# A change to a kernel

A Trainium2 kernel in Tile for eight cores. Each change is traced through the code before it is run; then its result is given, and at the end why.

## The inputs

From the reference program:

~~~python
D_MODEL = 1024
BATCH = 1
SEQ = 512
DEPTH = 1
D_MIX = D_MODEL
D_ATTN = D_MIX // 2
D_POOL = D_MIX - D_ATTN
HEAD_DIM = 64
ATTN_HEADS = D_ATTN // HEAD_DIM
DILATED_PATTERNS = ((128, 1), (512, 4), (2048, 16))
WBLK = 128
POOL_WINDOWS = (2, 4, 8, 16)
N_POOL_GROUPS = len(POOL_WINDOWS)
POOL_GROUP_DIM = D_POOL // N_POOL_GROUPS
PEER_HEADS = 8
N_KEYS = 128
N_EXPERTS = N_KEYS * N_KEYS
PEER_TOPK = 16
PEER_QDIM = 256
PEER_HALF = PEER_QDIM // 2
TOKEN_CHUNK = 128
EPS = 1e-6
NEG = -1e30
kernel_name = "hymba_dilated_pool_peer_block"
_drawn_inputs = setup_float32
def setup_float32(seed: int = 0) -> dict:
    key = jax.random.key(0)
    ks = jax.random.split(key, 13)
    f32 = jnp.float32
    x = jax.random.normal(ks[0], (BATCH, SEQ, D_MODEL), f32)
    norm_mix = 1.0 + 0.1 * jax.random.normal(ks[1], (DEPTH, D_MODEL), f32)
    w_in = jax.random.normal(ks[2], (DEPTH, D_MODEL, 3 * D_ATTN + D_POOL), f32) * D_MODEL ** -0.5
    w_pool = jax.random.normal(ks[3], (DEPTH, N_POOL_GROUPS, POOL_GROUP_DIM, POOL_GROUP_DIM), f32) * POOL_GROUP_DIM ** -0.5
    pool_scale = 1.0 + 0.1 * jax.random.normal(ks[4], (DEPTH, D_POOL), f32)
    w_out = jax.random.normal(ks[5], (DEPTH, D_MIX, D_MODEL), f32) * D_MIX ** -0.5
    norm_ffn = 1.0 + 0.1 * jax.random.normal(ks[6], (DEPTH, D_MODEL), f32)
    w_query = jax.random.normal(ks[7], (DEPTH, D_MODEL, PEER_HEADS * PEER_QDIM), f32) * D_MODEL ** -0.5
    sub_keys = jax.random.normal(ks[8], (DEPTH, PEER_HEADS, 2, N_KEYS, PEER_HALF), f32) * PEER_HALF ** -0.5
    expert_u = jax.random.normal(ks[9], (DEPTH, N_EXPERTS, D_MODEL), f32) * D_MODEL ** -0.5
    expert_v = jax.random.normal(ks[10], (DEPTH, N_EXPERTS, D_MODEL), f32) * PEER_TOPK ** -0.5
    norm_final = 1.0 + 0.1 * jax.random.normal(ks[11], (D_MODEL,), f32)
    return {"x": x, "norm_mix": norm_mix, "w_in": w_in, "w_pool": w_pool, "pool_scale": pool_scale,
            "w_out": w_out, "norm_ffn": norm_ffn, "w_query": w_query, "sub_keys": sub_keys,
            "expert_u": expert_u, "expert_v": expert_v, "norm_final": norm_final}
def setup_float32(seed=0):
    import zlib
    import numpy as np
    out = dict(_drawn_inputs(seed))
    spreads = {}
    factors = {}
    for name, (base, spread) in spreads.items():
        noise = np.random.default_rng([zlib.crc32(name.encode()), seed]).standard_normal(out[name].shape)
        drawn = base * np.exp(spread * noise) if base else spread * noise
        out[name] = __import__('jax').numpy.asarray(drawn.astype(out[name].dtype))
    for name, factor in factors.items():
        out[name] = (out[name] * factor).astype(out[name].dtype)
    return out
def setup_inputs():
    return {k: jnp.asarray(v).astype(jnp.bfloat16) for k, v in setup_float32(0).items()}
~~~

## The kernel

This version passes the check below.

~~~python
import numpy as np
import ml_dtypes
from concourse import mybir, bass
BF = mybir.dt.bfloat16
F32 = mybir.dt.float32
I32 = mybir.dt.int32
ALU = mybir.AluOpType
ACTF = mybir.ActivationFunctionType
RSQRT = ACTF.Abs_reciprocal_sqrt
AX = mybir.AxisListType
ALL = ("core_a", "core_b", "hbm")
NEG = -1e30
EPS = 1e-6
bf = ml_dtypes.bfloat16
def input_shard_spec():
    return {
        "expert_u": (None, ALL, None),
        "expert_v": (None, ALL, None),
        "w_query": (None, None, ALL),
        "sub_keys": (None, ALL, None, None, None),
    }
def _consts():
    q = np.arange(128)[:, None]
    k = np.arange(128)[None, :]
    def lnc(off):
        d = q - k + 128 * off
        c = ((d >= 0) & (d <= 128)).astype(int) + ((d >= 0) & (d % 4 == 0)) + ((d >= 0) & (d % 16 == 0))
        m = np.where(c > 0, np.log(np.maximum(c, 1)), NEG).astype(np.float32)
        hi = m.astype(bf)
        lo = np.where(c > 0, m - hi.astype(np.float32), 0.0).astype(bf)
        return hi, lo
    m0, m1, m2 = lnc(0), lnc(1), lnc(2)
    mask = np.concatenate([np.concatenate([m2[x], m2[x], m1[x], m0[x]], 1) for x in range(2)], 1)
    ident = np.eye(128, dtype=np.float32).astype(bf)
    p = np.arange(128)
    sel = (p[:, None] % 16 == np.arange(16)[None, :]).astype(np.float32)
    pat = np.concatenate([(p[:, None] // 8) == (p[None, :] // 8), (p[:, None] // 4) == (p[None, 0:64] // 4)], 1) / 1024.0
    code = np.broadcast_to(np.array([a * 16 + b for a, b in _cand()], np.float32), (128, 50))
    cb = np.concatenate([mask.astype(bf), sel.astype(bf), pat.astype(bf), code.astype(bf)], 1)
    bands = np.zeros((8, 128, 272), np.float32)
    inv = np.zeros((8, 64, 129), np.float32)
    for c in range(8):
        w = (2, 4, 8, 16)[c // 2]
        s = np.arange(128)[:, None]
        t = np.arange(128)[None, :]
        band = ((t - s >= 0) & (t - s < w)).astype(np.float32)
        eye = np.eye(128)
        bands[c, :, 0:128] = band - eye * np.minimum(t + 1, w)
        bands[c, :, 128:256] = band - eye * w
        bands[c, :, 256:272] = (t + 128 - s < w)[:, 0:16]
        inv[c, :, 0:128] = 1.0 / np.minimum(np.arange(128) + 1, w)
        inv[c, :, 128] = 1.0 / w
    return ident, cb, bands.astype(bf), inv
def _cand():
    out = [(0, b) for b in range(16)]
    out += [(a, 0) for a in range(1, 16)]
    out += [(1, b) for b in range(1, 8)]
    out += [(2, b) for b in range(1, 5)]
    out += [(3, b) for b in range(1, 4)]
    out += [(4, b) for b in range(1, 3)]
    out += [(a, 1) for a in range(5, 8)]
    return out
def kernel(tc, ins, outs):
    nc = tc.nc
    V, S, P, T = nc.vector, nc.scalar, nc.gpsimd, nc.tensor
    G8 = [list(range(8))]
    id_n, cb_n, bands_n, inv_n = _consts()
    id_d = nc.inline_tensor(id_n, name="c_id")
    cb_d = nc.inline_tensor(cb_n, name="c_bf")
    bands_d = nc.inline_tensor(bands_n, name="c_band")
    inv_d = nc.inline_tensor(inv_n, name="c_inv")
    SYNC = mybir.DependencyInfo(mybir.DependencyClass.Sync, mybir.DependencyReason.DATA)
    stream = []
    def paced(depth, **kw):
        d = nc.sync.dma_start(**kw)
        if len(stream) >= depth:
            tc.add_manual_dep(d.ins, stream[-depth].ins.name, SYNC, reason="pace the weight stream")
        stream.append(d)
        return d
    ET = mybir.EngineType
    with tc.sbuf_pool(name="sb", bufs=1) as sb, tc.psum_pool(name="ps", bufs=1) as ps, \
            tc.manual_schedule(engines={ET.PE, ET.Activation, ET.DVE, ET.Pool, ET.SP}):
        def bank(dt, n, name, tag="b", bufs=5):
            return ps.tile([128, n], dt, name=name, tag=tag, bufs=bufs)
        def after(d, instr):
            tc.add_manual_dep(d.ins, instr.ins.name, SYNC, reason="hold the weight stream")
        x = sb.tile([128, 4, 1024], BF, name="x", tag="t8", bufs=3)
        xv = ins["x"][0].rearrange("(a p) d -> p a d", p=128)
        ident_t = sb.tile([128, 128], BF, name="ident")
        ident = ident_t[:]
        vec = sb.tile([20, 128], BF, name="vec")
        nc.sync.dma_start(out=x[:, 0, :], in_=xv[:, 0, :])
        nc.sync.dma_start(out=ident, in_=id_d[:, :])
        nc.sync.dma_start(out=x[:, 1, :], in_=xv[:, 1, :])
        nc.sync.dma_start(out=vec[0:8], in_=ins["norm_mix"][0].rearrange("(a p) -> a p", p=128))
        for a in (2, 3):
            nc.sync.dma_start(out=x[:, a, :], in_=xv[:, a, :])
        pid = nc.sync.partition_id()
        win = sb.tile([128, 8, 4, 64], BF, name="win", tag="s4")
        wv = ins["w_in"][0].rearrange("(a p) (k c) -> p a k c", p=128, k=4)
        for k in range(4):
            nc.sync.dma_start(out=win[:, :, k, :], in_=wv[:, :, k, bass.ds(pid * 64, 64)])
        cb = sb.tile([128, 1024 + 16 + 192 + 50], BF, name="cb")
        nc.sync.dma_start(out=cb[:], in_=cb_d[:, :])
        bands = sb.tile([128, 272], BF, name="bands", tag="bands", bufs=1)
        inv = sb.tile([128, 129], F32, name="inv", tag="inv", bufs=1)
        xo = sb.tile([64, 1024], BF, name="xo", tag="s2", bufs=4)
        epst = sb.tile([128, 1], F32, name="epst")
        V.memset(epst[:], EPS)
        dummy = sb.tile([128, 1], F32, name="dummy")
        def preload(func):
            S.activation(out=dummy[:], in_=epst[:], func=func)
        preload(RSQRT)
        wrm = sb.tile([128, 512], BF, name="wrm")
        V.memset(wrm[:], 0.0)
        def stir(n):
            pw = bank(F32, 512, "pw")
            for _ in range(n):
                T.matmul(pw[:], wrm[:, 0:128], wrm[:], start=True, stop=True)
        stir(5)
        onesf_t = sb.tile([128, 128], F32, name="onesf")
        V.memset(onesf_t[:], 1.0)
        onesf = onesf_t[:]
        onesb_t = sb.tile([128, 128], BF, name="onesb")
        V.memset(onesb_t[:], 1.0)
        onesb = onesb_t[:]
        qsc = sb.tile([128, 1], F32, name="qsc")
        V.memset(qsc[0:64], 0.125)
        V.memset(qsc[64:128], 1.0)
        kz = sb.tile([128, 512], BF, name="kz", tag="kz", bufs=1)
        V.memset(kz[64:128], 0.0)
        woa, wop = [], []
        wa = []
        for g in range(4):
            w = sb.tile([128, 2, 1024], BF, name="w4", tag="w4", bufs=8)
            if g < 3:
                P.memset(w[64:128], 0.0)
            wa.append(w)
            woa += [w[:, 0, :], w[:, 1, :]]
        wpool = sb.tile([128, 4, 2, 128], BF, name="wpool", tag="wpool", bufs=1)
        P.memset(wpool[0:64], 0.0)
        smalls = [(vec[8:16], ins["norm_ffn"][0].rearrange("(a p) -> a p", p=128)),
                  (vec[16:20], ins["pool_scale"][0].rearrange("(a p) -> a p", p=128)),
                  (bands[:], bands_d[bass.ds(pid, 1), :, :].rearrange("o p f -> (o p) f")),
                  (inv[64:128], inv_d[bass.ds(pid, 1), :, :].rearrange("o p f -> (o p) f"))]
        xov = ins["x"][0].rearrange("(t r j) d -> r t j d", t=4, r=8)
        for t in range(4):
            smalls.append((xo[t * 16:(t + 1) * 16, :], xov[bass.ds(pid, 1), t].rearrange("o j d -> (o j) d")))
        big = [(wa[g][0:64], ins["w_out"][0, g * 128:(g + 1) * 128].rearrange("(r p) d -> p r d", p=64)) for g in range(4)]
        big.append((wpool[64:128], ins["w_pool"][0].rearrange("g (h p) d -> p g h d", h=2)))
        for g in range(2):
            w = sb.tile([128, 2, 1024], BF, name="w4", tag="w4", bufs=8)
            for h in range(2):
                big.append((w[:, h], ins["w_out"][0, 512 + g * 256 + h * 128:640 + g * 256 + h * 128]))
            wop += [w[:, 0, :], w[:, 1, :]]
        for n, (o, i) in enumerate(big):
            paced(3, out=o, in_=i)
            if n < len(smalls):
                nc.sync.dma_start(out=smalls[n][0], in_=smalls[n][1])
        mask = cb[:, 0:1024]
        vecT = sb.tile([128, 20], BF, name="vecT")
        gmix, gffn, pscale = vecT[:, 0:8], vecT[:, 8:16], vecT[:, 16:20]
        ss = sb.tile([128, 4], F32, name="ss")
        rstd = sb.tile([128, 4], F32, name="rstd")
        xT = sb.tile([128, 8, 512], BF, name="xT", tag="t8", bufs=3)
        winb = sb.tile([128, 8, 256], BF, name="winb", tag="g4", bufs=4)
        def fold(E, k):
            E.tensor_tensor(winb[:, :, k * 64:(k + 1) * 64], win[:, :, k, :],
                            gmix.unsqueeze(2).to_broadcast([128, 8, 64]), op=ALU.mult)
        def root(a0, a1):
            S.activation(out=rstd[:, a0:a1], in_=ss[:, a0:a1], func=RSQRT, scale=1.0 / 1024, bias=epst[:])
        for a in range(4):
            pt = ps.tile([128, 8, 128], BF, name="pt", tag="t", bufs=2)
            for k in range(8):
                T.transpose(pt[:, k, :], x[:, a, k * 128:(k + 1) * 128], ident)
            V.tensor_copy(xT[:, :, a * 128:(a + 1) * 128], pt[:])
            sq = sb.tile([128, 1024], BF, name="sq", tag="s2", bufs=4)
            S.activation(out=sq[:], in_=x[:, a, :], func=ACTF.Square, accum_out=ss[:, a:a + 1])
            if a == 0:
                pvec = ps.tile([128, 20], BF, name="pvec", tag="f", bufs=1)
                T.transpose(pvec[:, 0:8], vec[0:8], ident[0:8, 0:8])
                V.tensor_copy(gmix, pvec[:, 0:8])
            if a == 2:
                root(0, 3)
        root(3, 4)
        dg = sb.tile([128, 4, 128], F32, name="dg", tag="s2", bufs=4)
        prb = ps.tile([128, 512], F32, name="prb", tag="f", bufs=1)
        def rowscale(a0, a1):
            for a in range(a0, a1):
                S.mul(dg[:, a, :], ident, rstd[:, a:a + 1])
                T.matmul(prb[:, a * 128:(a + 1) * 128], onesf, dg[:, a, :], start=True, stop=True)
        fold(P, 1)
        fold(V, 0)
        fold(P, 3)
        fold(V, 2)
        P.memset(wa[3][64:128], 0.0)
        stir(2)
        rowscale(0, 4)
        pqk = bank(F32, 512, "pqk")
        for k in range(8):
            T.matmul(pqk[:], winb[:, k, 0:128], xT[:, k, :], start=(k == 0), stop=(k == 7))
        qT = sb.tile([128, 512], BF, name="qT", tag="qT", bufs=1)
        rb = sb.tile([128, 512], F32, name="rb", tag="s2", bufs=4)
        S.copy(rb[:], prb[:])
        preload(ACTF.Exp)
        V.scalar_tensor_tensor(kz[0:64], pqk[64:128, :], 1.0, rb[64:128, :], op0=ALU.mult, op1=ALU.mult)
        for c in (slice(384, 512), slice(0, 384)):
            V.scalar_tensor_tensor(qT[:, c], pqk[:, c], qsc[:], rb[:, c], op0=ALU.mult, op1=ALU.mult)
        ORD = (3, 2, 1, 0)
        psc, mx, den, pe, pn, ptp, pT = [[None] * 4 for _ in range(7)]
        prob = sb.tile([128, 8, 512], BF, name="prob", tag="t8", bufs=3)
        def masks(a):
            n = (a + 1) * 128
            psc[a] = bank(F32, 512, "psc")
            T.matmul(psc[a][:, 0:n], ident, mask[:, 512 - n:512], start=True, stop=False)
            T.matmul(psc[a][:, 0:n], ident, mask[:, 1024 - n:1024], start=False, stop=False)
        def score(a):
            n = (a + 1) * 128
            T.matmul(psc[a][:, 0:n], qT[:, a * 128:(a + 1) * 128], kz[:, 0:n], start=False, stop=True)
        def peak(a):
            n = (a + 1) * 128
            mx[a] = sb.tile([128, 1], F32, name="mx", bufs=4)
            V.tensor_reduce(mx[a][:], psc[a][:, 0:n], axis=AX.X, op=ALU.max, negate=True)
            pe[a] = prob[:, a]
            den[a] = sb.tile([128, 1], F32, name="den", bufs=4)
            S.activation(out=pe[a][:, 0:n], in_=psc[a][:, 0:n], func=ACTF.Exp, bias=mx[a][:], accum_out=den[a][:])
        msend = sb.tile([128, 8, 4, 16], BF, name="msend")
        po = [None] * 4
        sends = []
        def norm(a):
            n = (a + 1) * 128
            pn[a] = prob[:, 4 + a]
            V.reciprocal(den[a][:], den[a][:])
            d = V.tensor_scalar(pn[a][:, 0:n], pe[a][:, 0:n], den[a][:], None, op0=ALU.mult)
            ptp[a] = ps.tile([128, 4, 128], BF, name="ptp", tag="t", bufs=2)
            for b in range(a + 1):
                T.transpose(ptp[a][:, b, :], pn[a][:, b * 128:(b + 1) * 128], ident)
            return d
        def flip(a):
            pT[a] = prob[:, a].rearrange("p (b q) -> p b q", b=4)
            V.tensor_copy(pT[a][:, 0:a + 1, :], ptp[a][:, 0:a + 1, :])
        def windows():
            pwin = ps.tile([128, 4, 128], F32, name="pwin", tag="f", bufs=1)
            T.matmul(pwin[:, 0, :], vz[:, 0, :], bands[:, 0:128], start=True, stop=True)
            for a in range(1, 4):
                T.matmul(pwin[:, a, :], vz[:, a, :], bands[:, 128:256], start=True, stop=False)
                T.matmul(pwin[:, a, 0:16], vz[:, a - 1, :], bands[:, 256:272], start=False, stop=True)
            S.mul(msend[64:128, :, 1:4, :].rearrange("p s a j -> p a s j"),
                  pwin[64:128, 1:4, :].rearrange("p a (s j) -> p a s j", j=16), inv[64:128, 128:129])
            return pwin
        def window0(pwin):
            sends.append(V.tensor_tensor(msend[64:128, :, 0, :], pwin[64:128, 0, :].rearrange("p (s j) -> p s j", j=16),
                                         inv[64:128, 0:128].rearrange("p (s j) -> p s j", j=16), op=ALU.mult))
        def attend(a):
            if a % 2:
                po[a] = bank(F32, 256, "po")
            p_ = po[a | 1][:, a % 2 * 128:a % 2 * 128 + 128]
            for b in range(a + 1):
                T.matmul(p_, vz[:, b, :], pT[a][:, b, :], start=(b == 0), stop=(b == a))
            if a % 2 == 0:
                sends.append(S.copy(msend[0:64, :, a:a + 2, :].rearrange("p s a j -> p a s j"),
                                    po[a | 1][0:64, :].rearrange("p (a s j) -> p a s j", a=2, j=16)))
        vz = sb.tile([128, 4, 128], BF, name="vz")
        pvz = [ps.tile([128, 2, 128], F32, name="pvz", tag="f", bufs=1), None]
        def values(a):
            for k in range(8):
                T.matmul(pvz[a // 2][:, a % 2, :], xT[:, k, a * 128:(a + 1) * 128], winb[:, k, 128:256],
                         start=(k == 0), stop=(k == 7))
        def scale_values(a):
            S.mul(vz[:, a, :], pvz[a // 2][:, a % 2, :], rstd[:, a:a + 1])
        for a in ORD:
            masks(a)
        pvz[1] = ps.tile([128, 2, 128], F32, name="pvz2", tag="b", bufs=5)
        score(3)
        peak(3)
        score(2)
        peak(2)
        values(0)
        values(1)
        scale_values(0)
        scale_values(1)
        score(1)
        score(0)
        values(2)
        values(3)
        norm(3)
        peak(1)
        norm(2)
        scale_values(2)
        scale_values(3)
        peak(0)
        flip(3)
        pwin = windows()
        attend(3)
        norm(1)
        flip(2)
        attend(2)
        norm(0)
        flip(1)
        window0(pwin)
        attend(1)
        flip(0)
        attend(0)
        uv = ins["expert_u"][0].rearrange("(a p) c -> p a c", p=128)
        vv = ins["expert_v"][0].rearrange("(a p) c -> p a c", p=128)
        un = []
        def load_u(g, dep=None):
            u = sb.tile([128, 2, 1024], BF, name="un", tag="un", bufs=3)
            d = paced(2, out=u[:], in_=uv[:, 2 * g:2 * g + 2, :])
            if dep is not None:
                after(d, dep)
            un.append(u)
        u = sb.tile([128, 2, 1024], BF, name="un", tag="un", bufs=3)
        paced(4, out=u[:], in_=uv[:, 0:2, :])
        un.append(u)
        keys = sb.tile([128, 2, 128], BF, name="keys")
        paced(4, out=keys[:], in_=ins["sub_keys"][0, 0].rearrange("p k c -> k p c"))
        wq = sb.tile([128, 8, 256], BF, name="wq")
        wqv = ins["w_query"][0].rearrange("(a p) c -> p a c", p=128)
        paced(3, out=wq[:, 0:4], in_=wqv[:, 0:4])
        after(paced(3, out=wq[:, 4:8], in_=wqv[:, 4:8]), sends[-1])
        load_u(1)
        u34 = sb.tile([128, 4, 1024], BF, name="u34", tag="t8", bufs=3)
        ud = []
        def load_ud(g, u=None, dep=None):
            if u is None:
                u = sb.tile([128, 2, 1024], BF, name="ud", tag="un", bufs=3)[:]
            for q in range(4):
                kw = dict(out=u[32 * q:32 * q + 32].rearrange("p a (e c) -> p (a e) c", e=4),
                          in_=ins["expert_u"][0][g * 256:(g + 1) * 256, q * 256:(q + 1) * 256].rearrange("(a p) c -> p a c", p=32))
                if q == 0:
                    d = paced(2, **kw)
                    if dep is not None:
                        after(d, dep)
                else:
                    d = nc.sync.dma_start(**kw)
                    if q == 3:
                        stream[-1] = d
            ud.append(u)
        load_ud(2)
        load_ud(3, u34[:, 0:2, :])
        keyc_t = sb.tile([128, 128], I32, name="keyc")
        P.iota(keyc_t[:], pattern=[[1, 128]], base=0, channel_multiplier=0)
        keyc = keyc_t[:]
        code_t = sb.tile([128, 50], I32, name="code")
        P.tensor_copy(code_t[:], cb[:, 1232:1282])
        code = code_t[:]
        pat_t = sb.tile([128, 192], F32, name="pat")
        P.tensor_copy(pat_t[:], cb[:, 1040:1232])
        pat = [pat_t[:, 0:128], pat_t[0:64, 128:192]]
        sel_t = sb.tile([128, 4, 16, 4], BF, name="sel")
        P.memset(sel_t[:], 0.0)
        for kk in range(4):
            P.tensor_copy(sel_t[:, kk, :, kk], cb[:, 1024:1040])
        sel = sel_t[:].rearrange("p a j k -> p a (j k)")
        identf = sb.tile([128, 128], F32, name="identf")
        P.tensor_copy(identf[:], ident)
        mrecv = sb.tile([128, 8, 64], BF, name="mrecv")
        hall = [sb.tile([128, 8, 4, 64], BF, name=f"hall{h}") for h in range(2)]
        lrecv = sb.tile([128, 192], BF, name="lrecv")
        gx = [sb.tile([128, 8, 16, 16], BF, name=f"gx{t}") for t in range(4)]
        yrecv = [sb.tile([128, 8, 128], BF, name=f"yr{t}") for t in range(3)]
        ylast = [sb.tile([128, 512], BF, name=f"yl{h}") for h in range(2)]
        frecv = [sb.tile([128, 8, 128], BF, name=f"fr{t}") for t in range(3)]
        frecv.append(sb.tile([64, 8, 256], BF, name="fr3"))
        shared = [mrecv[:], hall[0][:], hall[1][:], lrecv[:]] + [g[:] for g in gx] + [y[:] for y in yrecv + ylast] + [f[:] for f in frecv]
        with tc.collective(replica_groups=G8, shared_outs=shared, sems=17) as cc:
            cc.remote_dma_broadcast_einops(mrecv[:], msend[:].rearrange("p s t j -> p s (t j)"),
                                           remote_sem=cc.sems[0], rearrange="R p S f -> S p R f")
            cc.wait_inc(cc.sems[0], 16, acquire=[mrecv[:]])
            iotab = sb.tile([128, 128, 16], BF, name="iotab")
            P.iota(iotab[:], pattern=[[1, 128], [0, 16]], base=0, channel_multiplier=0, allow_small_or_imprecise_dtypes=True)
            iota16 = sb.tile([128, 16, 16], BF, name="iota16")
            P.iota(iota16[:], pattern=[[1, 16], [0, 16]], base=0, channel_multiplier=0, allow_small_or_imprecise_dtypes=True)
            uT = sb.tile([128, 16, 8, 128], BF, name="uT")
            def prep_u(e, E):
                pu = ps.tile([128, 8, 128], BF, name="pu", tag="t", bufs=2)
                for k in range(8):
                    T.transpose(pu[:, k, :], un[e // 2][:, e % 2, k * 128:(k + 1) * 128], ident)
                if E is V:
                    V.tensor_copy(uT[:, e], pu[:])
                else:
                    S.copy(uT[:, e], pu[:])
            pv2 = ps.tile([128, 20], BF, name="pv2", tag="f", bufs=1)
            T.transpose(pv2[:], vec[:], ident[0:20, 0:20])
            V.tensor_copy(vecT[:, 8:20], pv2[:, 8:20])
            pxo = ps.tile([128, 8, 64], BF, name="pxo", tag="t", bufs=2)
            for k in range(8):
                T.transpose(pxo[:, k, :], xo[:, k * 128:(k + 1) * 128], ident[0:64, 0:64])
            xoT = sb.tile([128, 8, 64], BF, name="xoT")
            V.tensor_copy(xoT[:], pxo[:])
            preload(RSQRT)
            stir(1)
            prep_u(0, S)
            prep_u(1, S)
            pmx = bank(F32, 256, "pmx")
            for g in range(4):
                for h in range(2):
                    T.matmul(pmx[:, g * 64:(g + 1) * 64], wpool[:, g, h, :], mrecv[:, 2 * g + h, :],
                             start=(h == 0), stop=(h == 1))
            mixT = sb.tile([128, 4, 64], BF, name="mixT")
            V.tensor_tensor(mixT[:], pmx[:].rearrange("p (g t) -> p g t", g=4),
                            pscale.unsqueeze(2).to_broadcast([128, 4, 64]), op=ALU.mult)
            x2T = sb.tile([128, 8, 64], F32, name="x2T")
            sqT = sb.tile([128, 8, 64], BF, name="sqT")
            x2g = sb.tile([128, 8, 64], F32, name="x2g", tag="s2", bufs=4)
            for k0, k1 in ((0, 4), (4, 7), (7, 8)):
                px2 = bank(F32, 64 * (k1 - k0), "px2")
                for k in range(k0, k1):
                    o = px2[:, (k - k0) * 64:(k - k0 + 1) * 64]
                    kd = k * 128
                    for r in range(8):
                        T.matmul(o, woa[r][:, kd:kd + 128], mrecv[:, r, :], start=(r == 0), stop=False)
                    for g in range(4):
                        T.matmul(o, wop[g][:, kd:kd + 128], mixT[:, g, :], start=False, stop=(g == 3))
                ks = slice(k0, k1)
                V.tensor_tensor(x2T[:, ks], px2[:].rearrange("p (k t) -> p k t", k=k1 - k0), xoT[:, ks], op=ALU.add)
                S.activation(out=sqT[:, ks], in_=x2T[:, ks], func=ACTF.Square)
                V.tensor_tensor(x2g[:, ks], x2T[:, ks], gffn[:, ks].unsqueeze(2).to_broadcast([128, k1 - k0, 64]), op=ALU.mult)
            pss = bank(F32, 64, "pss")
            for k in range(8):
                T.matmul(pss[:], onesb, sqT[:, k, :], start=(k == 0), stop=(k == 7))
            r2 = sb.tile([128, 64], F32, name="r2")
            S.activation(out=r2[:], in_=pss[:], func=RSQRT, scale=1.0 / 1024, bias=epst[:])
            preload(ACTF.Gelu)
            hfT = sb.tile([128, 8, 64], BF, name="hfT", tag="qT", bufs=1)
            for hf in range(2):
                ks = slice(hf * 4, hf * 4 + 4)
                h_done = V.tensor_tensor(hfT[:, ks], x2g[:, ks], r2[:].unsqueeze(1).to_broadcast([128, 4, 64]), op=ALU.mult)
                cc.remote_dma_broadcast_einops(hall[hf][:].rearrange("p r k t -> p r (k t)"),
                                               hfT[:, ks].rearrange("p k t -> p (k t)"),
                                               remote_sem=cc.sems[1 if hf == 0 else 15], repeat="R p f -> S p R f")
                cc.wait_inc(cc.sems[1 if hf == 0 else 15], 16, acquire=[hall[hf][:]])
            pk = ps.tile([128, 2, 128], BF, name="pk", tag="f", bufs=1)
            for p_ in range(2):
                T.transpose(pk[:, p_, :], keys[:, p_, :], ident)
            keysT = sb.tile([128, 2, 128], BF, name="keysT")
            V.tensor_copy(keysT[:], pk[:])
            for e in range(2, 4):
                prep_u(e, S)
            def flip_u(e):
                V.transpose(out=uT[:, e].rearrange("p k (a c) -> p a k c", a=4),
                            in_=ud[e // 2 - 2][:, e % 2].rearrange("p (a k c) -> p a k c", a=4, k=8))
            for e in range(4, 8):
                flip_u(e)
            x2row = sb.tile([64, 8, 128], F32, name="x2row", tag="s4")
            for h in range(2):
                pxr = bank(F32, 512, "pxr")
                for k in range(4):
                    T.transpose(pxr[0:64, k * 128:(k + 1) * 128], x2T[:, h * 4 + k, :], identf[:])
                S.copy(x2row[:, h * 4:h * 4 + 4, :], pxr[0:64].rearrange("t (k c) -> t k c", k=4))
            load_ud(4, u34[:, 2:4, :], h_done)
            hallp = sb.tile([128, 4, 8, 2, 64], BF, name="hallp", tag="t8", bufs=3)
            for g in range(4):
                for q in range(4):
                    (nc.sync if q % 2 else nc.scalar).dma_start(
                        out=hallp[32 * g:32 * g + 32, q].rearrange("p r h t -> p r (h t)"),
                        in_=hall[g // 2][32 * q:32 * q + 32, :, g % 2 * 2:g % 2 * 2 + 2, :].rearrange("p r h t -> p r (h t)"))
            qr = sb.tile([128, 2, 4, 128], BF, name="qr", tag="s2", bufs=4)
            for p_ in range(2):
                pq = bank(F32, 512, "pq")
                for k in range(8):
                    mm = T.matmul(pq[:], wq[:, k, p_ * 128:(p_ + 1) * 128], hall[k // 4][:, :, k % 4, :], start=(k == 0), stop=(k == 7))
                    if p_ == 0 and k == 0:
                        q_first = mm
                S.copy(qr[:, p_].rearrange("p t (r j) -> p r t j", r=8),
                       pq[:].rearrange("p (r t j) -> p r t j", r=8, t=4))
            load_ud(5)
            x2d = nc.dram_tensor("x2_rows", [64, 1024], F32)
            d_out = paced(2, out=x2d[:, :], in_=x2row[:].rearrange("t k c -> t (k c)"))
            for g in range(6, 8):
                load_ud(g)
            vt = []
            for g in range(8):
                w = sb.tile([128, 2, 1024], BF, name="w4", tag="w4", bufs=8)
                paced(2, out=w[:], in_=vv[:, 2 * g:2 * g + 2, :])
                vt += [w[:, 0, :], w[:, 1, :]]
            x2r = sb.tile([128, 3, 128], F32, name="x2r", tag="wpool", bufs=1)
            x2l = sb.tile([64, 256], F32, name="x2l", tag="kz", bufs=1)
            for d in (paced(2, out=x2r[:], in_=x2d[0:48, :].rearrange("(t j) (k c) -> (j k) t c", t=3, k=8)),
                      paced(2, out=x2l[:], in_=x2d[48:64, :].rearrange("j (k c) -> (j k) c", k=4))):
                tc.add_manual_dep(d.ins, d_out.ins.name, SYNC, reason="rows written")
            gfin4 = sb.tile([64, 256], BF, name="gfin4")
            paced(2, out=gfin4[:], in_=ins["norm_final"].rearrange("(k c) -> k c", k=4).unsqueeze(0).to_broadcast([16, 4, 256]))
            gfin = sb.tile([128, 128], BF, name="gfin")
            paced(2, out=gfin[:], in_=ins["norm_final"].rearrange("(k c) -> k c", k=8).unsqueeze(0).to_broadcast([16, 8, 128]))
            act = [sb.tile([128, 8, 4, 128], BF, name="act", tag="t8", bufs=3) for _ in range(2)]
            def hidden(e):
                pa = bank(F32, 512, "pa")
                for k in range(8):
                    T.matmul(pa[:], uT[:, e, k, :], hall[k // 4][:, :, k % 4, :] if e < 4 else hallp[:, k % 4, :, k // 4, :], start=(k == 0), stop=(k == 7))
                S.activation(out=act[e // 8][:, e % 8].rearrange("p t (r j) -> p r t j", r=8),
                             in_=pa[:].rearrange("p (r t j) -> p r t j", r=8, t=4), func=ACTF.Gelu)
            for e in range(8, 10):
                flip_u(e)
            hidden(0)
            sc = sb.tile([128, 4, 2, 128], I32, name="sc", tag="s4")
            for t2 in range(2):
                psr = bank(F32, 512, "psr")
                for t in range(2):
                    for p_ in range(2):
                        c = (t * 2 + p_) * 128
                        T.matmul(psr[:, c:c + 128], qr[:, p_, t2 * 2 + t, :], keysT[:, p_, :], start=True, stop=True)
                V.scalar_tensor_tensor(sc[:, t2 * 2:t2 * 2 + 2].rearrange("p t h k -> p (t h) k"),
                                       psr[:].bitcast(I32).rearrange("p (c k) -> p c k", k=128), -128,
                                       keyc.unsqueeze(1).to_broadcast([128, 4, 128]),
                                       op0=ALU.bitwise_and, op1=ALU.bitwise_or)
            top = sb.tile([128, 4, 2, 16], F32, name="top", tag="inv", bufs=1)
            scf = sc[:].bitcast(F32)
            def top16(views):
                for o, v in views:
                    V.max(out=o[:, 0:8], in_=v)
                for o, v in views:
                    V.match_replace(out=v, in_to_replace=o[:, 0:8], in_values=v, imm_value=-3.0e38)
                for o, v in views:
                    V.max(out=o[:, 8:16], in_=v)
            for t in range(4):
                top16([(top[:, t, p_], scf[:, t, p_, :]) for p_ in range(2)])
                flip_u(10 + t)
            flip_u(14)
            flip_u(15)
            idx = sb.tile([128, 4, 2, 16], I32, name="idx")
            V.tensor_scalar(idx[:], top[:].bitcast(I32), 127, None, op0=ALU.bitwise_and)
            idxe = sb.tile([128, 2, 4, 16, 16], BF, name="idxe", tag="g4", bufs=4)
            for p_ in range(2):
                P.tensor_copy(idxe[:, p_], idx[:, :, p_, :].unsqueeze(3).to_broadcast([128, 4, 16, 16]))
            cand = sb.tile([128, 4, 50], F32, name="cand")
            def seg(o, n, a0, a1, b0, b1):
                ta = top[:, :, 0, a0:a1]
                tb = top[:, :, 1, b0:b1]
                if a1 - a0 == 1:
                    ta = ta.to_broadcast([128, 4, n])
                if b1 - b0 == 1:
                    tb = tb.to_broadcast([128, 4, n])
                V.tensor_tensor(cand[:, :, o:o + n], ta, tb, op=ALU.add)
            seg(0, 16, 0, 1, 0, 16)
            seg(16, 15, 1, 16, 0, 1)
            seg(31, 7, 1, 2, 1, 8)
            seg(38, 4, 2, 3, 1, 5)
            seg(42, 3, 3, 4, 1, 4)
            seg(45, 2, 4, 5, 1, 3)
            seg(47, 3, 5, 8, 1, 2)
            cp = sb.tile([128, 4, 50], I32, name="cp")
            V.scalar_tensor_tensor(cp[:], cand[:].bitcast(I32), -256, code.unsqueeze(1).to_broadcast([128, 4, 50]),
                                   op0=ALU.bitwise_and, op1=ALU.bitwise_or)
            cpf = cp[:].bitcast(F32)
            best = sb.tile([128, 4, 16], F32, name="best")
            top16([(best[:, t], cpf[:, t, :]) for t in range(4)])
            gt = sb.tile([128, 4, 16], F32, name="gt")
            V.tensor_tensor(gt[:], best[:], best[:, :, 0:1].to_broadcast([128, 4, 16]), op=ALU.subtract)
            pos = sb.tile([128, 2, 64], I32, name="pos")
            bi = best[:].bitcast(I32).rearrange("p t k -> p (t k)")
            V.tensor_scalar(pos[:, 0], bi, 255, 4, op0=ALU.bitwise_and, op1=ALU.logical_shift_right)
            V.tensor_scalar(pos[:, 1], bi, 15, None, op0=ALU.bitwise_and)
            posb = sb.tile([128, 2, 64], BF, name="posb")
            V.tensor_copy(posb[:], pos[:])
            lst = sb.tile([128, 3, 4, 16], BF, name="lst")
            eq = sb.tile([128, 8, 16, 16], BF, name="eq", tag="g4", bufs=4)
            V.tensor_tensor(eq[:], posb[:].rearrange("p h (t k) -> p (h t) k", t=4).unsqueeze(2).to_broadcast([128, 8, 16, 16]),
                            iota16[:].unsqueeze(1).to_broadcast([128, 8, 16, 16]), op=ALU.is_equal)
            V.tensor_tensor(eq[:], eq[:], idxe[:].rearrange("p h t a k -> p (h t) a k"), op=ALU.mult)
            for w in (8, 4, 2):
                V.tensor_tensor(eq[:, :, 0:w], eq[:, :, 0:w], eq[:, :, w:2 * w], op=ALU.add)
            V.tensor_tensor(lst[:, 0:2].rearrange("p h t k -> p (h t) k"), eq[:, :, 0], eq[:, :, 1], op=ALU.add)
            gs = sb.tile([128, 4], F32, name="gs")
            for e in range(1, 5):
                hidden(e)
            S.activation(out=gt[:], in_=gt[:], func=ACTF.Exp)
            V.tensor_reduce(gs[:], gt[:], axis=AX.X, op=ALU.add)
            V.reciprocal(gs[:], gs[:])
            V.tensor_tensor(lst[:, 2], gt[:], gs[:].unsqueeze(2).to_broadcast([128, 4, 16]), op=ALU.mult)
            for e in range(5, 10):
                hidden(e)
            lsend = sb.tile([16, 8, 4, 3, 16], BF, name="lsend", tag="s4")
            for t2 in range(2):
                pl = ps.tile([128, 8, 128], BF, name="pl", tag="t", bufs=2)
                for t in range(2):
                    for f in range(3):
                        T.transpose(pl[0:16, t * 3 + f, :], lst[:, f, t2 * 2 + t, :], ident)
                for t in range(2):
                    V.tensor_copy(lsend[:, :, t2 * 2 + t].rearrange("k s f j -> k f s j"),
                                  pl[0:16, t * 3:t * 3 + 3, :].rearrange("k f (s j) -> k f s j", s=8))
            cc.remote_dma_broadcast_einops(lrecv[:], lsend[:].rearrange("k s t f j -> k s (t f j)"),
                                           remote_sem=cc.sems[2], rearrange="R k S f -> S (R k) f")
            cc.wait_inc(cc.sems[2], 16, acquire=[lrecv[:]])
            lf = lrecv[:].rearrange("p (t f j) -> p t f j", t=4, f=3)
            oij = []
            def onehots(t):
                oi = sb.tile([128, 128, 16], BF, name="oi", tag="g4", bufs=4)
                oj = sb.tile([128, 128, 16], BF, name="oj", tag="g4", bufs=4)
                bc = lambda f: lf[:, t, f, :].unsqueeze(1).to_broadcast([128, 128, 16])
                V.tensor_tensor(oj[:], iotab[:], bc(1), op=ALU.is_equal)
                V.tensor_tensor(oj[:], oj[:], bc(2), op=ALU.mult)
                V.tensor_tensor(oi[:], iotab[:], bc(0), op=ALU.is_equal)
                oij.append((oi, oj))
            gsends = {}
            def dense(t, j4s):
                oi, oj = oij[t]
                if j4s[0] == 0:
                    gsends[t] = sb.tile([128, 8, 16, 16], BF, name="gsend", tag="un", bufs=3)
                gsend = gsends[t]
                for j4 in j4s:
                    pg = ps.tile([128, 4, 128], F32, name="pg", tag="t", bufs=2)
                    for j1 in range(4):
                        j = j4 * 4 + j1
                        T.matmul(pg[:, j1, :], oj[:, :, j], oi[:, :, j], start=True, stop=True)
                    S.copy(gsend[:, :, :, j4 * 4:j4 * 4 + 4].rearrange("p s i j -> p j s i"),
                           pg[:].rearrange("p j (s i) -> p j s i", s=8))
                if j4s[-1] == 3:
                    cc.remote_dma_broadcast_einops(gx[t][:].rearrange("p r i j -> p r (i j)"),
                                                   gsend[:].rearrange("p s i j -> p s (i j)"),
                                                   remote_sem=cc.sems[3 + t], rearrange="R p S f -> S p R f")
                    cc.wait_inc(cc.sems[3 + t], 16, acquire=[gx[t][:]])
            def gate(t, h):
                av = act[h][:, :, t, :].rearrange("p e (r j) -> p e r j", r=8)
                V.tensor_tensor(av, av, gx[t][:, :, h * 8:h * 8 + 8, :].rearrange("p r e j -> p e r j"), op=ALU.mult)
            onehots(0)
            onehots(1)
            hidden(10)
            hidden(11)
            hidden(12)
            dense(0, (0, 1))
            hidden(13)
            dense(0, (2, 3))
            onehots(2)
            hidden(14)
            dense(1, (0, 1))
            gate(0, 0)
            hidden(15)
            dense(1, (2, 3))
            gate(0, 1)
            onehots(3)
            py = [None] * 4
            def value(t, es, hs=(0, 1)):
                if es[0] == 0:
                    if hs[0] == 0:
                        py[t] = [None, None]
                    for h in hs:
                        py[t][h] = bank(F32, 512, "py")
                for e in es:
                    for h in hs:
                        T.matmul(py[t][h][:], act[e // 8][:, e % 8, t, :], vt[e][:, h * 512:(h + 1) * 512],
                                 start=(e == 0), stop=(e == 15))
            def reduce_out(t):
                ysend = sb.tile([128, 8, 128], BF, name="ysend", tag="s2", bufs=4)
                yf = ysend[:].rearrange("p k c -> p (k c)")
                S.copy(yf[:, 0:512], py[t][0][:])
                V.tensor_copy(yf[:, 512:1024], py[t][1][:])
                cc.remote_dma_broadcast_einops(yrecv[t][:], ysend[:], remote_sem=cc.sems[7 + t],
                                               rearrange="R (S p) k f -> S (p k) R f")
                cc.wait_inc(cc.sems[7 + t], 16, acquire=[yrecv[t][:]])
            def send_half(h, ysend):
                sem = cc.sems[10 if h == 0 else 16]
                cc.remote_dma_broadcast_einops(ylast[h][:], ysend[:], remote_sem=sem, rearrange="R (S p) f -> S (R p) f")
                cc.wait_inc(sem, 16, acquire=[ylast[h][:]])
            fin = {}
            def squares(t, y, n, c):
                fs = sb.tile([128, 1], F32, name="fs", bufs=2)
                fsq = sb.tile([128, 256], BF, name="fsq", tag="bands", bufs=1)
                S.activation(out=fsq[0:n, 0:c], in_=y, func=ACTF.Square, accum_out=fs[0:n])
                fin[t] = y, fs
            def total(t):
                acc = sb.tile([128, 128], F32, name="acc", bufs=2)
                V.tensor_reduce(acc[:], yrecv[t][:].rearrange("p r f -> p f r"), axis=AX.X, op=ALU.add)
                V.tensor_tensor(acc[:], acc[:], x2r[:, t, :], op=ALU.add)
                squares(t, acc[:], 128, 128)
            def total_last(half):
                if half == 0:
                    fin[3] = ps.tile([64, 256], F32, name="px3", tag="f", bufs=1)
                    T.matmul(fin[3][:], identf[0:64, 0:64], x2l[:], start=True, stop=False)
                for kk in range(half * 2, half * 2 + 2):
                    T.matmul(fin[3][:], sel[:, kk, :], ylast[half][:, kk % 2 * 256:kk % 2 * 256 + 256],
                             start=False, stop=(kk == 3))
                if half == 1:
                    squares(3, fin[3][:], 64, 256)
            def finish(t):
                y, fs = fin[t]
                n, c, k = (64, 256, 4) if t == 3 else (128, 128, 8)
                pfs = bank(F32, 1, "pfs")
                T.matmul(pfs[0:n], pat[t // 3], fs[0:n], start=True, stop=True)
                fr = sb.tile([128, 1], F32, name="frs", bufs=2)
                S.activation(out=fr[0:n], in_=pfs[0:n], func=RSQRT, bias=epst[0:n])
                fo = sb.tile([128, 256], BF, name="fo", bufs=2)
                V.scalar_tensor_tensor(fo[0:n, 0:c], y, fr[0:n], (gfin4 if t == 3 else gfin)[:], op0=ALU.mult, op1=ALU.mult)
                cc.remote_dma_broadcast_einops(frecv[t][:], fo[0:n, 0:c], remote_sem=cc.sems[11 + t], repeat="R p f -> S p R f")
                cc.wait_inc(cc.sems[11 + t], 16, acquire=[frecv[t][:]])
                ov = outs[0][0, t * 128:(t + 1) * 128].rearrange("(r j) (k c) -> (j k) r c", r=8, k=k)
                nc.sync.dma_start(out=ov, in_=frecv[t][:])
            preload(RSQRT)
            value(0, range(0, 8))
            dense(2, (0, 1))
            gate(1, 0)
            gate(1, 1)
            value(0, range(8, 16))
            dense(2, (2, 3))
            reduce_out(0)
            for c in range(2):
                value(1, range(c * 4, c * 4 + 4))
                dense(3, (c * 2,))
                dense(3, (c * 2 + 1,))
            gate(2, 0)
            gate(2, 1)
            total(0)
            value(1, range(8, 12))
            finish(0)
            value(1, range(12, 16))
            reduce_out(1)
            gate(3, 0)
            gate(3, 1)
            value(2, range(0, 10))
            total(1)
            value(2, range(10, 14))
            finish(1)
            value(2, range(14, 16))
            reduce_out(2)
            value(3, range(0, 12), (0,))
            total(2)
            value(3, range(12, 16), (0,))
            yh0 = sb.tile([128, 512], BF, name="yhalf", tag="s2", bufs=4)
            V.tensor_copy(yh0[:], py[3][0][:])
            send_half(0, yh0)
            finish(2)
            pq4 = [bank(F32, 256, "pq4") for _ in range(2)]
            for e in range(16):
                for h in range(2):
                    T.matmul(pq4[h][:], act[e // 8][:, e % 8, 3, :], vt[e][:, 512 + h * 256:768 + h * 256],
                             start=(e == 0), stop=(e == 15))
            yh1 = sb.tile([128, 512], BF, name="yhalf", tag="s2", bufs=4)
            S.copy(yh1[:, 0:256], pq4[0][:])
            V.tensor_copy(yh1[:, 256:512], pq4[1][:])
            send_half(1, yh1)
            total_last(0)
            total_last(1)
            finish(3)
~~~

## The check

Each version is built for the chip and then run in the instruction-level simulator with its race detector on. The run must end, and the outputs must be finite and agree with the reference within bounds. A version can fail by a data race, a semaphore race, a deadlock, NaN or inf, wrong values, a read of memory that it has not written, or a refusal by the build. The simulator fills memory that was never written with NaN and refuses most reads of bytes that still belong to an earlier tile. Tile gives a tile its slot at its first write; tiles of one tag take their slots in the order in which the code first writes them, while other ready work may be reordered; a deadlock over slots is found when the kernel is built.

## Change 1, to the kernel above

~~~diff
--- before.py
+++ after.py
@@ -443,7 +443,8 @@
                             in_=ud[e // 2 - 2][:, e % 2].rearrange("p (a k c) -> p a k c", a=4, k=8))
             for e in range(4, 8):
                 flip_u(e)
-            x2row = sb.tile([64, 8, 128], F32, name="x2row", tag="s4")
+            sc = sb.tile([128, 4, 2, 128], I32, name="sc", tag="s4")
+            x2row = sb.tile([64, 8, 128], F32, name="x2row", tag="w4", bufs=8)
             for h in range(2):
                 pxr = bank(F32, 512, "pxr")
                 for k in range(4):
@@ -453,7 +454,7 @@
             hallp = sb.tile([128, 4, 8, 2, 64], BF, name="hallp", tag="t8", bufs=3)
             for g in range(4):
                 for q in range(4):
-                    (nc.sync if q % 2 else nc.scalar).dma_start(
+                    (nc.sync if q % 2 else nc.gpsimd).dma_start(
                         out=hallp[32 * g:32 * g + 32, q].rearrange("p r h t -> p r (h t)"),
                         in_=hall[g // 2][32 * q:32 * q + 32, :, g % 2 * 2:g % 2 * 2 + 2, :].rearrange("p r h t -> p r (h t)"))
             qr = sb.tile([128, 2, 4, 128], BF, name="qr", tag="s2", bufs=4)
@@ -494,7 +495,6 @@
             for e in range(8, 10):
                 flip_u(e)
             hidden(0)
-            sc = sb.tile([128, 4, 2, 128], I32, name="sc", tag="s4")
             for t2 in range(2):
                 psr = bank(F32, 512, "psr")
                 for t in range(2):
@@ -517,8 +517,6 @@
             for t in range(4):
                 top16([(top[:, t, p_], scf[:, t, p_, :]) for p_ in range(2)])
                 flip_u(10 + t)
-            flip_u(14)
-            flip_u(15)
             idx = sb.tile([128, 4, 2, 16], I32, name="idx")
             V.tensor_scalar(idx[:], top[:].bitcast(I32), 127, None, op0=ALU.bitwise_and)
             idxe = sb.tile([128, 2, 4, 16, 16], BF, name="idxe", tag="g4", bufs=4)
@@ -580,6 +578,8 @@
                 for t in range(2):
                     V.tensor_copy(lsend[:, :, t2 * 2 + t].rearrange("k s f j -> k f s j"),
                                   pl[0:16, t * 3:t * 3 + 3, :].rearrange("k f (s j) -> k f s j", s=8))
+            flip_u(14)
+            flip_u(15)
             cc.remote_dma_broadcast_einops(lrecv[:], lsend[:].rearrange("k s t f j -> k s (t f j)"),
                                            remote_sem=cc.sems[2], rearrange="R k S f -> S (R k) f")
             cc.wait_inc(cc.sems[2], 16, acquire=[lrecv[:]])
~~~

### Trace

1. Hunks, in order.
 - Hunk 1: `sc` is created earlier, still tag `s4` (bufs 1). `x2row` moves from `s4` to `w4` (bufs 8).
 - Hunk 2: the even-`q` `hallp` copies go from `nc.scalar` to `nc.gpsimd`. No index changes.
 - Hunk 3: the later `sc = sb.tile(...)` line goes.
 - Hunk 4: `flip_u(14)` and `flip_u(15)` leave the spot after the `top16` loop.
 - Hunk 5: the two flips return after the `lsend` copies, before the `lrecv` broadcast.

2. Does creating `sc` before `x2row` upset `s4`? A slot is given at first write, and the first write of `sc` is still `V.scalar_tensor_tensor(sc[:, t2 * 2:...` after `hidden(0)`. First writes in `s4` are now `win`, `sc`, `lsend`. The last readers of `win` are the four `fold` calls, long before. `sc` is last touched by the `top16` calls through `scf`; `lsend` is written later on the same Vector stream. The chain has no backward edge. Sizes per partition: `win` 8·4·64·2 = 4096, `sc` 4·2·128·4 = 4096, `lsend` 8·4·3·16·2 = 3072. The name `sc` has no other user between the two places.

3. Does `x2row` fit `w4`? It takes 8·128·4 = 4096 bytes; a `w4` tile takes 2·1024·2 = 4096. The tag does not grow and bufs agrees at 8.

4. Can the `w4` rotation deadlock? First writes: `wa[0..3]` are tiles 1–4, the two `wop` tiles 5–6, `x2row` 7, and the `vt` loads g=0..7 are 8–15. Load g=0 takes the eighth slot. Load g=1 needs `wa[0]`, last read by the `px2` matmuls, which precede. Middle, g=4: `wa[3]`, same readers. Loads g=5 and g=6 need the `wop` tiles, read by those same matmuls. Last, g=7: it needs `x2row`, whose only reader is `d_out = paced(2, out=x2d[:, :], in_=x2row[:]...`. That DMA stands on the sync queue ahead of every `vt` load and waits only on the two `S.copy` writes and the pace, so g=7 waits on something already issued.

5. Could g=7 overwrite `x2row` while `d_out` still reads it? Queue order would not settle this: the Trainium skill's DMA page says DMAs on one queue are not ordered in completion. The slot release depends on all accessors of `x2row`, `d_out` included, so Tile puts a completion wait on the g=7 load. The re-read of `x2d` keeps its `reason="rows written"` dependency.

6. Are the Pool-issued copies legal? They are plain BF16 SBUF to SBUF: no cast, no transpose, no PSUM. Trip g=0, q=0: out `hallp[0:32, 0]` as [32, 8, 128], in `hall[0][0:32, :, 0:2, :]` as [32, 8, 128]. Middle g=2, q=2: `hallp[64:96, 2]` from `hall[1][64:96, :, 0:2, :]`. Last on Pool, g=3, q=2: `hallp[96:128, 2]` from `hall[1][64:96, :, 2:4, :]`. Partitions lie in dim 0 on both sides. Each has 32·8 = 256 runs of 256 bytes, about 16 per engine over 16 engines, far from a descriptor limit.

7. Do they read `hall` too early, or stall Pool in a cycle? Each reads `hall[g // 2]`, acquired by the `cc.wait_inc(...)` lines above; both broadcasts precede in code. If the broadcasts issue from Pool, they stand ahead of these copies, so no core waits on its own later send. Which engine carries the `cc` calls is not printed. Pool's next work, the `idxe` copies, merely comes later.

8. Are the readers ordered? `hidden(e)` for e ≥ 4 reads `hallp`, and Tile waits on each DMA's completion whichever queue issued it. `hallp` takes a freed `t8` slot; `x`, `xT` and `prob` finished before `mrecv`, so that wait is also met. Vector perf modes may starve Pool's descriptor generation, which costs only time.

9. Are `uT[:, 14]` and `uT[:, 15]` written before use? `flip_u(14)` reads `ud[5]`, the tile of `load_ud(7)`. Between the old and new places only `hidden(1)`..`hidden(9)` run. `hidden(14)` and `hidden(15)` come after `onehots(2)`, past the flips.

10. Does holding `ud[5]` longer block tag `un` (bufs 3)? First writes: two `un`, then `ud(2)`, `ud(5)`, `ud(6)`, `ud(7)`, then `gsend` 0, 1, 2, 3. Even if the first `gsend` waited for `ud(7)`, the flips stand before `dense(0, (0, 1))`. `load_ud(7)` itself needs the `ud(2)` tile, freed by `flip_u(4)` and `flip_u(5)`. The flips wait on no send that comes after the `lrecv` broadcast, so that broadcast is not held in a circle.

11. Weighing: no fault was found. The riskiest access is vt load g=7 reusing the `x2row` slot, closed by `d_out` standing earlier and the release wait. The residue is local Pool DMAs mixed with the unprinted collective machinery. The forecast is a pass.

Verdict before the run: it passes the check (chance of passing: 85 in 100).

### Result

The version passed the check.

## Why change 1 passed

A near version deadlocked:

~~~text
concourse.bass_interp.DeadlockException: Deadlock detected!
Tile pa_923 (needed by I-924, InstMatmult from kernel.py::492) is waiting for a slot of tag 'b' of pool 'ps' (bufs=5); all of that tag's slots are held by pa_893, pa_903, pa_913, psr_764, psr_770.
Tile sc_654 (needed by I-769, InstTensorScalarPtr from kernel.py::504) is waiting for a slot of tag 'w4' of pool 'sb' (bufs=8); all of that tag's slots are held by w4_726, w4_728, w4_730, w4_732, w4_734, w4_736, w4_738, w4_740.
If the tiles on a line above must be live at the same time, raise bufs= for their tag or give some of them another tag.
[cut]
~~~

From that version to this one:

~~~diff
--- before.py
+++ after.py
@@ -444,5 +444,5 @@
             for e in range(4, 8):
                 flip_u(e)
-            sc = sb.tile([128, 4, 2, 128], I32, name="sc", tag="w4", bufs=8)
+            sc = sb.tile([128, 4, 2, 128], I32, name="sc", tag="s4")
             x2row = sb.tile([64, 8, 128], F32, name="x2row", tag="w4", bufs=8)
             for h in range(2):
~~~

The rule, from the statement of the check: a tile gets its slot at its first write, and a tag's tiles are first written in code order. The `tile()` call's position counts for nothing.

The place most easily broken is `sc`. Its first write, `V.scalar_tensor_tensor(sc[:, t2 * 2:...`, comes after all eight `vt` loads. With `tag="s4"` the order is `win`, `sc`, `lsend`: `sc` needs only `win`, whose readers are the `fold` calls.

The near version gave `sc` `tag="w4"`. There it is the 16th tile: `wa` 1–4, `wop` 5–6, `x2row` 7, `vt` 8–15. The message shows sc_654 waiting while w4_726 to w4_740 hold all eight slots. By that count these are the `vt` tiles. They are freed only after `value` and the `pq4` matmuls, which read `act` gated by `gx`. That comes from `gsend`, from the one-hots of `lrecv`, from `lst`, from `top`, from `sc`: a cycle. The waiting pa_923 is likely a consequence: psr_764 and psr_770 feed `sc`, and the pa tiles probably sit behind the `Exp` on `gt`.

`x2row` may stay in `w4`. Its reader `d_out` precedes every `vt` load, and one of those loads, g=7 by the count, reuses its slot.

The trace in hindsight. Step 2 decided it, by dating `sc` from its first write and finding only `win` ahead of it. Step 4's count of `w4` closes the `x2row` half; recounted, 15 tiles over 8 slots, g=7 after `x2row`.

Step 9 is false in "only `hidden(1)`..`hidden(9)` run": `idx`, `idxe`, `cand`, `best`, `eq`, `lst` and the `lsend` copies run there too. None reads `uT`, so its conclusion holds.

Step 4's "waits only on the two `S.copy` writes and the pace" leaves out the queue: `d_out` also stands behind the sync-issued `hallp` copies and `load_ud(5)`. None of these waits on a `vt` load, so the conclusion holds.

Step 7 left open which engine carries the `cc` sends. The pass does not show which engine that is. It shows only that the Pool-issued `hallp` copies cause no fault in the simulator; the chip was not run.

To carry over. When a tile changes tag or its `tile()` call moves, place it in the tag's order by its first write. Then check that whatever frees the slot it needs does not itself depend on that tile.
